# A change to a kernel

A Trainium2 kernel in Tile for eight cores. Each change is traced through the code before it is run; then its result is given, and at the end why.

## The inputs

From the reference program:

~~~python
D_MODEL = 1024
BATCH = 1
SEQ = 1024
DEPTH = 2
N_A = DEPTH // 2
N_B = DEPTH - N_A
CHUNK = 64
LEFT_CHUNKS = 8
BAND = (LEFT_CHUNKS + 1) * CHUNK
PAD = LEFT_CHUNKS * CHUNK
D_RNN = D_MODEL
LRU_BLOCKS = 8
LRU_BW = D_RNN // LRU_BLOCKS
CONV_W = 4
LRU_C = 8.0
N_HEADS = 16
HEAD_DIM = D_MODEL // N_HEADS
MAX_REL = 2 * CHUNK
MIN_REL = -(CHUNK - 1)
NREL = MAX_REL - MIN_REL + 1
D_FF = 4 * D_MODEL
EPS = 1e-6
kernel_name = 'yoco_rglru_chunk_relbias_hybrid'
_drawn_inputs = setup_float32
def setup_float32(seed: int = 0) -> dict:
    key = jax.random.key(0)
    ks = jax.random.split(key, 24)
    f32 = jnp.float32
    def nrm(k, shape, fan_in):
        return jax.random.normal(k, shape, f32) * (fan_in ** -0.5)
    def gain(k, shape):
        return 1.0 + 0.05 * jax.random.normal(k, shape, f32)
    x = jax.random.normal(ks[0], (BATCH, SEQ, D_MODEL), f32)
    a_norm = gain(ks[1], (N_A, D_MODEL))
    a_w_in = nrm(ks[2], (N_A, D_MODEL, 2 * D_RNN), D_MODEL)
    a_conv_w = nrm(ks[3], (N_A, CONV_W, D_RNN), CONV_W)
    a_conv_b = 0.01 * jax.random.normal(ks[4], (N_A, D_RNN), f32)
    a_w_gate = nrm(ks[5], (N_A, LRU_BLOCKS, LRU_BW, 2 * LRU_BW), LRU_BW)
    a_b_gate = 0.01 * jax.random.normal(ks[6], (N_A, LRU_BLOCKS, 2 * LRU_BW), f32)
    u = jax.random.uniform(ks[7], (N_A, D_RNN), f32, 0.9, 0.999)
    base = u ** (1.0 / LRU_C)
    a_lambda = jnp.log(base) - jnp.log1p(-base)
    a_w_out = nrm(ks[8], (N_A, D_RNN, D_MODEL), D_RNN)
    kv_norm = gain(ks[9], (D_MODEL,))
    w_kv = nrm(ks[10], (D_MODEL, 2 * N_HEADS * HEAD_DIM), D_MODEL)
    k_norm = gain(ks[11], (HEAD_DIM,))
    b_norm = gain(ks[12], (N_B, D_MODEL))
    b_w_q = nrm(ks[13], (N_B, D_MODEL, N_HEADS * HEAD_DIM), D_MODEL)
    b_q_norm = gain(ks[14], (N_B, HEAD_DIM))
    b_rel_bias = 0.1 * jax.random.normal(ks[15], (N_B, N_HEADS, NREL), f32)
    b_w_o = nrm(ks[16], (N_B, N_HEADS * HEAD_DIM, D_MODEL), N_HEADS * HEAD_DIM)
    mlp_norm = gain(ks[17], (DEPTH, D_MODEL))
    w_up = nrm(ks[18], (DEPTH, D_MODEL, D_FF), D_MODEL)
    w_down = nrm(ks[19], (DEPTH, D_FF, D_MODEL), D_FF)
    return {'x': x, 'a_norm': a_norm, 'a_w_in': a_w_in, 'a_conv_w': a_conv_w,
            'a_conv_b': a_conv_b, 'a_w_gate': a_w_gate, 'a_b_gate': a_b_gate,
            'a_lambda': a_lambda, 'a_w_out': a_w_out, 'kv_norm': kv_norm, 'w_kv': w_kv,
            'k_norm': k_norm, 'b_norm': b_norm, 'b_w_q': b_w_q, 'b_q_norm': b_q_norm,
            'b_rel_bias': b_rel_bias, 'b_w_o': b_w_o, 'mlp_norm': mlp_norm,
            'w_up': w_up, 'w_down': w_down}
def setup_float32(seed=0):
    import zlib
    import numpy as np
    out = dict(_drawn_inputs(seed))
    spreads = {}
    factors = {'a_b_gate': 8.0,
     'kv_norm': 5.237,
     'k_norm': 8.0,
     'b_norm': 8.0,
     'b_q_norm': 8.0,
     'b_rel_bias': 8.0}
    for name, (base, spread) in spreads.items():
        noise = np.random.default_rng([zlib.crc32(name.encode()), seed]).standard_normal(out[name].shape)
        drawn = base * np.exp(spread * noise) if base else spread * noise
        out[name] = __import__('jax').numpy.asarray(drawn.astype(out[name].dtype))
    for name, factor in factors.items():
        out[name] = (out[name] * factor).astype(out[name].dtype)
    return out
def setup_inputs():
    return {k: jnp.asarray(v).astype(jnp.bfloat16) for k, v in setup_float32(0).items()}
~~~

## The kernel

This version passes the check below.

~~~python
import numpy as np
import concourse.bass as bass
import concourse.tile as tile
from concourse import mybir
from concourse.kernels.custom_comms.operand import get_peer_info
from concourse.libnrt import ArmIdentity
F32 = mybir.dt.float32
F16 = mybir.dt.float16
BF16 = mybir.dt.bfloat16
ACTF = mybir.ActivationFunctionType
ALU = mybir.AluOpType
AX = mybir.AxisListType
ET = mybir.EngineType
ALL = ("core_a", "core_b", "hbm")
EPS = 1e-6
D = 1024
NK = 8
PIECES = [(256 * i, 256 * i + 256) for i in range(4)]
M_GROUPS = [(0, 1), (2, 3), (4, 5), (6,), (7,)]
HS = 64.0
GROUPS = [list(range(8))]
SET_LNEXP = "natural_log_exp_and_others"
SET_TANH = "exp_and_others"
SET_SQRT = "sqrt_and_others"
SET_GELU = "gelu_apprx_tanh_and_others"
PHYS = {ArmIdentity(k, n=128).logical: ArmIdentity(k, n=128).pa for k in range(128)}
def peer_mask(src, dst):
    return get_peer_info(src, dst).peer_dma_mask
def input_shard_spec():
    return {
        "a_conv_w": (None, None, ALL),
        "a_conv_b": (None, ALL),
        "a_w_gate": (None, ALL, None, None),
        "a_b_gate": (None, ALL, None),
        "a_lambda": (None, ALL),
        "b_rel_bias": (None, ALL, None),
        "w_up": (None, None, "hbm"),
        "w_down": (None, "hbm", None),
    }
def kernel(tc: tile.TileContext, ins: dict, outs: list) -> None:
    nc = tc.nc
    out = outs[0]
    V, S, G, T, Y = nc.vector, nc.scalar, nc.gpsimd, nc.tensor, nc.sync
    eye_d = nc.inline_tensor(np.eye(128, dtype=np.float16), name="eye_const")
    bias_scratch = nc.dram_tensor("bias_scratch", [2, 256], F16)
    with (
        tc.sbuf_pool(name="cst", bufs=1) as cst,
        tc.sbuf_pool(name="wp", bufs=11) as wp,
        tc.sbuf_pool(name="act", bufs=1) as act,
        tc.sbuf_pool(name="wk", bufs=3) as wk,
        tc.psum_pool(name="ps", bufs=1) as ps,
        tc.manual_schedule(engines={ET.Activation, ET.DVE, ET.PE}),
    ):
        turn_of = [0]
        def mm1(name="mm1", dt=F32, n=512, tag=None):
            if tag is None:
                tag = ("mm1", "acc")[turn_of[0] % 2]
                turn_of[0] += 1
            return ps.tile([128, n], dt, name=name, tag=tag, bufs=2)
        pb = []
        def wide_pool(first=False):
            if not first:
                pb.pop().__exit__(None, None, None)
            cm = tc.psum_pool(name="pb%d" % turn_of[0], bufs=2, reuse_waits="tile")
            pb[:] = [cm]
            wide[0] = cm.__enter__()
        wide = [None]
        def mm2(name="mm2"):
            return wide[0].tile([128, 1024], F32, name=name, tag="mm2")
        def narrow_pool():
            pb.pop().__exit__(None, None, None)
            cm = tc.psum_pool(name="pn", bufs=4, reuse_waits="tile")
            pb.append(cm)
            wide[0] = cm.__enter__()
        wide_pool(True)
        ghT = act.tile([128, 2, 8, 64], F16, name="ghT")
        xAB0 = act.tile([128, 2, 2, NK, 64], F16, name="xAB0")
        xAB1 = act.tile([128, 2, 2, NK, 64], F16, name="xAB1")
        h1 = act.tile([128, NK, 128], F16, name="h1")
        hid = act.tile([128, 2, 16, 128], F16, name="hid")
        prt0 = act.tile([128, 2, 512], F16, name="prt0")
        prt1 = act.tile([128, 2, 512], F16, name="prt1")
        k_all = act.tile([128, 8, 128], F16, name="k_all")
        q_all = act.tile([128, 8, 128], F16, name="q_all")
        v_all = act.tile([128, 8, 128], F16, name="v_all")
        o_all = act.tile([128, 2, 8, 64], F16, name="o_all")
        outg = [act.tile([128, 8, c1 - c0], BF16, name="outg%d" % i) for i, (c0, c1) in enumerate(PIECES)]
        shared = [ghT, xAB0, xAB1, prt0, prt1, k_all, q_all, v_all, o_all] + outg
        xT = wp.tile([128, NK, 512], BF16, name="xT0", tag="w"), wp.tile([128, NK, 512], BF16, name="xT1", tag="w")
        xTo = act.tile([128, NK, 128], BF16, name="xTo")
        pa_cm = tc.sbuf_pool(name="pa", bufs=1)
        pa = pa_cm.__enter__()
        win = pa.tile([128, 2, NK, 128], BF16, name="win")
        w_in = ins["a_w_in"][0].rearrange("(k p) (h n) -> p h k n", p=128, h=2)
        prowA = cst.tile([8, 128], BF16, name="prowA")
        prowC = cst.tile([8, 128], BF16, name="prowC")
        prow2 = cst.tile([34, 128], BF16, name="prow2")
        eye = cst.tile([128, 128], F16, name="eye")
        wg = pa.tile([128, 256], BF16, name="wg")
        rb = cst.tile([2, 192], BF16, name="rb")
        def rows_of(name):
            ap = ins[name]
            if name == "a_conv_w":
                return ap[0]
            if name == "a_b_gate":
                return ap[0, 0].rearrange("(g p) -> g p", p=128)
            if len(ap.shape) == 1:
                return ap.rearrange("(k p) -> k p", p=128)
            return ap.rearrange("l (k p) -> (l k) p", p=128)
        for t in range(4):
            Y.dma_start_transpose(out=xT[t // 2][:, :, 256 * (t % 2):256 * (t % 2) + 256],
                                  in_=ins["x"][0, 256 * t:256 * t + 256, :])
        G.dma_start(out=eye[:], in_=eye_d[:, :])
        G.dma_start(out=prowA[:], in_=rows_of("a_norm"))
        spid = S.partition_id()
        S.dma_start(out=win[:, 1, :, :], in_=w_in[:, 1, :, bass.ds(spid * 128, 128)])
        row = 0
        for name in ("a_conv_w", "a_conv_b", "a_b_gate", "a_lambda"):
            v = rows_of(name)
            G.dma_start(out=prowC[row:row + v.shape[0], :], in_=v)
            row += v.shape[0]
        G.dma_start(out=wg[:], in_=ins["a_w_gate"][0, 0])
        pid = Y.partition_id()
        Y.dma_start(out=win[:, 0, :, :], in_=w_in[:, 0, :, bass.ds(pid * 128, 128)])
        for h in range(2):
            Y.dma_start_transpose(out=xTo[:, :, 64 * h:64 * h + 64], in_=ins["x"][0, bass.ds(pid * 64 + 512 * h, 64), :])
        with tc.collective(
            replica_groups=GROUPS, sems=20, shared_outs=[t[:] for t in shared]
        ) as cc:
            sems = iter(cc.sems)
            def to_rank0(dst, src):
                sem = next(sems)
                for arm in tc.SwitchCoreId([ET.Pool], n=128):
                    rank = arm.logical % 8
                    root = PHYS[arm.logical - rank]
                    if rank:
                        mask = peer_mask(arm.pa, root)
                        cc.remote_dma(dst[:, rank, :], src, remote_sem=sem, pid=root.pnc, routing_id=root.rid,
                                      dma_engine_mask=mask)
                    else:
                        inc = 0
                        for r in range(1, 8):
                            inc += bin(peer_mask(PHYS[arm.logical + r], root)).count("1")
                        cc.wait_inc(sem, inc, acquire=[dst[:, 1:8, :]])
            def all2all(dst, src):
                sem = next(sems)
                inc = cc.remote_dma_broadcast_einops(dst, src, remote_sem=sem, rearrange="R p S f -> S p R f")
                cc.wait_inc(sem, inc, acquire=[dst])
            def to_peer(dst, src):
                sem = next(sems)
                for arm in tc.SwitchCoreId([ET.Pool], n=128):
                    cc.remote_dma(dst, src, remote_sem=sem, pid=arm.pa.pnc ^ 1, routing_id=arm.pa.rid,
                                  dma_engine_mask=0xFFFF)
                cc.wait_inc(sem, 16, acquire=[dst])
            stream = []
            def after(inst, earlier):
                tc.add_manual_dep(inst.ins, earlier.ins.name,
                                  mybir.DependencyInfo(mybir.DependencyClass.Sync, mybir.DependencyReason.DATA),
                                  reason="weights are loaded between the exchanges")
            def piece(t, ap, gate=None):
                i = Y.dma_start(out=t, in_=ap)
                if gate is not None:
                    after(i, gate)
                if len(stream) >= 2:
                    after(i, stream[-2])
                stream.append(i)
            def chunk(name, ap, gate=None):
                t = wp.tile(list(ap.shape), BF16, name=name, tag="w")
                piece(t[:], ap, gate)
                return t
            def chunks(name, aps, gate=None):
                return [chunk("%s%d" % (name, i), a, gate if i == 0 else None) for i, a in enumerate(aps)]
            def rows4(w):
                r = w.rearrange("(c j p) n -> c p j n", p=128, j=4)
                return [r[i] for i in range(r.shape[0])]
            def colsw(w, n=512):
                r = w.rearrange("(k p) n -> p k n", p=128)
                return [r[:, :, n * i:n * i + n] for i in range(w.shape[1] // n)]
            w_out = chunks("wo_a", rows4(ins["a_w_out"][0]))
            up0 = chunks("up0_", colsw(ins["w_up"][0])[0:1])
            row = 0
            for name in ("mlp_norm", "kv_norm", "b_norm"):
                v = rows_of(name)
                G.dma_start(out=prow2[row:row + v.shape[0], :], in_=v)
                row += v.shape[0]
            for v in (ins["k_norm"].rearrange("(o p) -> o p", o=1), ins["b_q_norm"][:, :]):
                for h in range(2):
                    G.dma_start(out=prow2[row:row + 1, 64 * h:64 * h + 64], in_=v)
                row += 1
            G.dma_start(out=rb[:], in_=ins["b_rel_bias"][0])
            epsc = cst.tile([128, 4], F32, name="epsc")
            V.memset(epsc[:, 0:1], EPS)
            V.memset(epsc[:, 1:2], EPS / HS)
            ones = cst.tile([128, 128], F16, name="ones")
            V.memset(ones[:], 1.0)
            onesD = cst.tile([128, 128], BF16, name="onesD")
            V.memset(onesD[:], 1.0 / D)
            bones = cst.tile([128, 128], BF16, name="bones")
            V.memset(bones[:], 0.0)
            V.memset(bones[0:64, 0:64], 1.0)
            V.memset(bones[64:128, 64:128], 1.0)
            rx = cst.tile([2, 256], F16, name="rx")
            V.memset(rx[:], 0.0)
            recp = pa.tile([128, 3 + D], F16, name="recp")
            V.memset(recp[:, 0:3], 0.0)
            winS = pa.tile([128, 2, NK, 128], F16, name="winS")
            cdg = pa.tile([128, 4, 128], BF16, name="cdg")
            gm = pa.tile([128, D], F16, name="gm")
            rsb = pa.tile([128, D], F32, name="rsb")
            cv = pa.tile([128, D], F16, name="cv")
            tr = pa.tile([128, D], F32, name="tr")
            ti = pa.tile([128, D], F32, name="ti")
            aa = pa.tile([128, D], F32, name="aa")
            th = tr
            hh = pa.tile([128, D], F32, name="hh")
            a2 = hh
            gl = pa.tile([128, D], F16, name="gl")
            gh = pa.tile([128, D], F16, name="gh")
            halves = [slice(0, 512), slice(512, 1024)]
            S.preload_act_table_set(SET_LNEXP)
            eyeD = cst.tile([128, 128], F32, name="eyeD")
            V.tensor_scalar(out=eyeD[:], in0=eye[:], scalar1=1.0 / D, scalar2=None, op0=ALU.mult)
            an_b = cst.tile([128, NK], BF16, name="an_b")
            def win_scale(eng, h, k0, k1):
                eng.tensor_tensor(out=winS[:, h, k0:k1], in0=win[:, h, k0:k1],
                                  in1=an_b[:, k0:k1].unsqueeze(2).to_broadcast([128, k1 - k0, 128]), op=ALU.mult)
            def gram(h, p=None, cs_=range(4)):
                p = mm1("gram") if p is None else p
                for c in cs_:
                    cs = slice(128 * c, 128 * c + 128)
                    for k in range(NK):
                        T.matmul(p[:, cs], lhsT=xT[h][:, k, cs], rhs=xT[h][:, k, cs],
                                 start=(k == 0), stop=(k == NK - 1), skip_group_check=True)
                return p
            def gram_diag(h, p):
                V.tensor_tensor(out=gm[:, halves[h]].rearrange("p (c t) -> p c t", c=4),
                                in0=p[:].rearrange("p (c t) -> p c t", c=4),
                                in1=eyeD[:].unsqueeze(1).to_broadcast([128, 4, 128]), op=ALU.mult)
            def row_rstd(h):
                sl = halves[h]
                p = mm1("msq")
                T.matmul(p[:], lhsT=ones[:], rhs=gm[:, sl], start=True, stop=True)
                S.activation(out=rsb[:, sl], in_=p[:], func=ACTF.Ln, bias=epsc[:, 0:1])
                S.activation(out=rsb[:, sl], in_=rsb[:, sl], func=ACTF.Exp, scale=-0.5)
            def proj_in(p, h, part, ks):
                for k in ks:
                    T.matmul(p[:], lhsT=winS[:, part, k, :], rhs=xT[h][:, k, :], start=(k == 0), stop=(k == NK - 1))
            def rec_evac(h, p, a=0, w=512):
                V.tensor_tensor(out=recp[:, 3 + 512 * h + a:3 + 512 * h + a + w], in0=p[:, a:a + w],
                                in1=rsb[:, 512 * h + a:512 * h + a + w], op=ALU.mult)
            def conv(h, a=0, w=512):
                p = mm1("cv%d" % h)
                s0 = 512 * h + a
                for k in range(4):
                    T.matmul(p[:, 0:w], lhsT=cdg[:, k, :], rhs=recp[:, s0 + k:s0 + k + w],
                             start=(k == 0), stop=(k == 3))
                V.tensor_scalar(out=cv[:, s0:s0 + w], in0=p[:, 0:w], scalar1=cb, scalar2=None, op0=ALU.add)
            def gates(h):
                p = mm2("gt%d" % h)
                for g in range(2):
                    T.matmul(p[:, 512 * g:512 * g + 512], lhsT=wg[:, 128 * g:128 * g + 128], rhs=cv[:, halves[h]],
                             start=True, stop=True)
                return p
            def gate_act(h, pg):
                sl = halves[h]
                S.activation(out=tr[:, sl], in_=pg[:, 0:512], func=ACTF.Tanh, scale=0.5, bias=hbg[:, 0:1])
                S.activation(out=aa[:, sl], in_=tr[:, sl], func=ACTF.Exp, scale=nk4[:], bias=nk4[:])
                S.activation(out=th[:, sl], in_=tr[:, sl], func=ACTF.Tanh, scale=k4[:], bias=k4[:])
                S.activation(out=ti[:, sl], in_=pg[:, 512:1024], func=ACTF.Tanh, scale=0.5, bias=hbg[:, 1:2])
            def decay(h):
                sl = halves[h]
                V.tensor_tensor(out=a2[:, sl], in0=aa[:, sl], in1=aa[:, sl], op=ALU.mult)
                V.scalar_tensor_tensor(out=th[:, sl], in0=a2[:, sl], scalar=1.0, in1=th[:, sl], op0=ALU.add, op1=ALU.mult)
            def drive(h):
                sl = halves[h]
                V.scalar_tensor_tensor(out=ti[:, sl], in0=ti[:, sl], scalar=1.0, in1=cv[:, sl], op0=ALU.add, op1=ALU.mult)
            def warm_up(n):
                p = mm1("warm")
                for _ in range(n):
                    T.matmul(p[:], lhsT=ones[:], rhs=ones[:].unsqueeze(1).to_broadcast([128, 4, 128]), start=True, stop=True)
            warm_up(8)
            g0 = gram(0, None, range(2))
            pp = mm1("ppA")
            T.matmul(pp[:, 0:8], lhsT=prowA[:], rhs=eye[0:8, 0:8], start=True, stop=True)
            V.tensor_copy(out=an_b[:], in_=pp[:, 0:8])
            warm_up(5)
            win_scale(V, 1, 0, 8)
            gram(0, g0, range(2, 4))
            gram_diag(0, g0)
            pp = mm1("ppC")
            T.matmul(pp[:, 0:8], lhsT=prowC[:], rhs=eye[0:8, 0:8], start=True, stop=True)
            pc = cst.tile([128, 8], F32, name="pc")
            V.tensor_copy(out=pc[:], in_=pp[:, 0:8])
            cw, cb, bg, lam = pc[:, 0:4], pc[:, 4:5], pc[:, 5:7], pc[:, 7:8]
            lt = cst.tile([128, 8], F32, name="lt")
            S.activation(out=lt[:, 0:1], in_=lam, func=ACTF.Abs)
            S.activation(out=lt[:, 1:2], in_=lt[:, 0:1], func=ACTF.Exp, scale=-1.0)
            V.tensor_scalar(out=lt[:, 2:3], in0=lt[:, 1:2], scalar1=1.0, scalar2=None, op0=ALU.add)
            S.activation(out=lt[:, 3:4], in_=lt[:, 2:3], func=ACTF.Ln)
            V.tensor_scalar(out=lt[:, 3:4], in0=lt[:, 3:4], scalar1=1e-30, scalar2=None, op0=ALU.add)
            V.tensor_scalar(out=lt[:, 2:3], in0=lt[:, 2:3], scalar1=-1.0, scalar2=1e-30, op0=ALU.add, op1=ALU.add)
            V.reciprocal(out=lt[:, 2:3], in_=lt[:, 2:3])
            V.tensor_tensor(out=lt[:, 3:4], in0=lt[:, 3:4], in1=lt[:, 2:3], op=ALU.mult)
            V.tensor_tensor(out=lt[:, 3:4], in0=lt[:, 3:4], in1=lt[:, 1:2], op=ALU.mult)
            V.tensor_scalar(out=lt[:, 4:5], in0=lam, scalar1=-1.0, scalar2=0.0, op0=ALU.mult, op1=ALU.max)
            V.tensor_tensor(out=lt[:, 4:5], in0=lt[:, 4:5], in1=lt[:, 3:4], op=ALU.add)
            k4 = cst.tile([128, 1], F32, name="k4")
            nk4 = cst.tile([128, 1], F32, name="nk4")
            V.tensor_scalar(out=k4[:], in0=lt[:, 4:5], scalar1=4.0, scalar2=None, op0=ALU.mult)
            V.tensor_scalar(out=nk4[:], in0=lt[:, 4:5], scalar1=-4.0, scalar2=None, op0=ALU.mult)
            r0 = mm1("rec0")
            proj_in(r0, 0, 1, range(0, 5))
            row_rstd(0)
            proj_in(r0, 0, 1, range(5, NK))
            for k in range(4):
                V.tensor_scalar(out=cdg[:, k, :], in0=eye[:], scalar1=cw[:, k:k + 1], scalar2=None, op0=ALU.mult)
            hbg = cst.tile([128, 2], F32, name="hbg")
            V.tensor_scalar(out=hbg[:], in0=bg, scalar1=0.5, scalar2=None, op0=ALU.mult)
            g1 = gram(1)
            rec_evac(0, r0)
            gram_diag(1, g1)
            conv(0)
            win_scale(V, 0, 0, 8)
            row_rstd(1)
            S.preload_act_table_set(SET_TANH)
            r1 = mm1("rec1")
            proj_in(r1, 1, 1, range(0, NK))
            pg0 = gates(0)
            gate_act(0, pg0)
            rec_evac(1, r1, 0, 256)
            rec_evac(1, r1, 256, 256)
            gp0 = mm1("gate0")
            proj_in(gp0, 0, 0, range(0, 1))
            conv(1, 0, 256)
            conv(1, 256, 256)
            proj_in(gp0, 0, 0, range(1, 4))
            pg1 = gates(1)
            proj_in(gp0, 0, 0, range(4, NK))
            gp1 = mm1("gate1")
            proj_in(gp1, 1, 0, range(NK))
            def keep_warm(rhs, n):
                p = mm1("warm")
                for _ in range(n):
                    T.matmul(p[:], lhsT=eye[:], rhs=rhs, start=True, stop=True)
            def gate_in(h, p):
                V.tensor_tensor(out=gl[:, halves[h]], in0=p[:], in1=rsb[:, halves[h]], op=ALU.mult)
            def scan(h):
                sl = halves[h]
                V.tensor_tensor(out=ti[:, sl], in0=th[:, sl], in1=ti[:, sl], op=ALU.mult)
                V.tensor_tensor_scan(out=hh[:, sl], data0=aa[:, sl], data1=ti[:, sl],
                                     initial=0.0 if h == 0 else hcar[:], op0=ALU.mult, op1=ALU.add)
            def sqrt(h):
                S.preload_act_table_set(SET_SQRT)
                S.activation(out=th[:, halves[h]], in_=th[:, halves[h]], func=ACTF.Sqrt, scale=0.25)
                S.preload_act_table_set(SET_GELU)
            def gated(h):
                sl = halves[h]
                S.activation(out=gl[:, sl], in_=gl[:, sl], func=ACTF.Gelu_apprx_tanh)
                c0, c1, c2 = 512 * h, 512 * h + 192, 512 * h + 512
                G.tensor_tensor(out=gh[:, c0:c1], in0=hh[:, c0:c1], in1=gl[:, c0:c1], op=ALU.mult)
                return V.tensor_tensor(out=gh[:, c1:c2], in0=hh[:, c1:c2], in1=gl[:, c1:c2], op=ALU.mult)
            sent = [None]
            def out_proj(w, src, res, dst, xAB, gain, h, eng):
                t = slice(64 * h, 64 * h + 64)
                for g in range(2):
                    ms = slice(4 * g, 4 * g + 4)
                    p = mm1("op")
                    for j in range(4):
                        m = 4 * g + j
                        for s in range(8):
                            T.matmul(p[:, 64 * j:64 * j + 64], lhsT=w[s // 4][:, s % 4, 128 * m:128 * m + 128],
                                     rhs=src[:, h, s, :], start=(s == 0), stop=(s == 7), skip_group_check=True)
                    yield
                    V.tensor_tensor(out=dst[:, ms, t], in0=p[:, 0:256].rearrange("p (m t) -> p m t", m=4),
                                    in1=res[:, ms, t], op=ALU.add)
                    sent[0] = eng.tensor_tensor(out=xAB[:, h, 0, ms, :], in0=dst[:, ms, t],
                                    in1=gain[:, ms].unsqueeze(2).to_broadcast([128, 4, 64]), op=ALU.mult)
                    yield
                to_peer(xAB[:, h, 1].rearrange("p k t -> p (k t)"), xAB[:, h, 0].rearrange("p k t -> p (k t)"))
            def k_outer(p, n, ks, lhsT, rhs, w=128, last=True):
                for i, k in enumerate(ks):
                    for j in range(n):
                        T.matmul(p[:, w * j:w * j + w], lhsT=lhsT(j, k), rhs=rhs(k), start=(i == 0 and j == 0),
                                 stop=(last and i == len(ks) - 1), skip_group_check=True)
            def mlp_up(up, xAB, h, j, r=None, dve=True):
                p = mm1("up")
                n = 2 if r is None else 1
                rs = slice(0, 2) if r is None else slice(r, r + 1)
                k_outer(p, 4, range(NK), lambda f, k: up[j][:, k, 128 * f:128 * f + 128],
                        lambda k: xAB[:, h, rs, k, :], w=64 * n)
                o = hid[:, rs, 4 * j:4 * j + 4, 64 * h:64 * h + 64].rearrange("p r f t -> p f r t")
                r_ = wk.tile([128, 512], F16, name="relu", tag="relu")
                i_ = S.activation(out=r_[:, 0:256 * n], in_=p[:, 0:256 * n], func=ACTF.Relu)
                rv = r_[:, 0:256 * n].rearrange("p (f r t) -> p f r t", f=4, r=n)
                (V if dve else G).tensor_tensor(out=o, in0=rv, in1=rv, op=ALU.mult)
                return i_
            def run(*gens):
                for g in gens:
                    for _ in g:
                        pass
            decay(0)
            drive(0)
            gate_in(0, gp0)
            sqrt(0)
            scan(0)
            hcar = pa.tile([128, 1], F32, name="hcar")
            V.tensor_copy(out=hcar[:], in_=hh[:, 511:512])
            g0_ = gated(0)
            S.preload_act_table_set(SET_TANH)
            pp = mm1("pp2")
            T.matmul(pp[:, 0:34], lhsT=prow2[:], rhs=eye[0:34, 0:34], start=True, stop=True)
            pc2 = cst.tile([128, 34], F32, name="pc2")
            V.tensor_copy(out=pc2[:], in_=pp[:, 0:34])
            kvn, bn, gkq = pc2[:, 16:24], pc2[:, 24:32], pc2[:, 32:34]
            mn = cst.tile([128, 16], F32, name="mn")
            V.tensor_scalar(out=mn[:], in0=pc2[:, 0:16], scalar1=HS ** -0.5, scalar2=None, op0=ALU.mult)
            gate_in(1, gp1)
            gate_act(1, pg1)
            keep_warm(cv[:, 0:512], 9)
            all2all(ghT[:, 0], gh[:, halves[0]].rearrange("p (s t) -> p s t", s=8))
            up0.append(chunk("up0_1", colsw(ins["w_up"][0])[1], g0_))
            w_up2 = colsw(ins["w_up"][0])[2]
            t_up2 = wp.tile(list(w_up2.shape), BF16, name="up0_2", tag="w")
            up0.append(t_up2)
            piece(t_up2[:, 0:4, :], w_up2[:, 0:4, :])
            op0 = out_proj(w_out, ghT, xTo, h1, xAB0, mn, 0, G)
            next(op0)
            next(op0)
            next(op0)
            V.tensor_tensor(out=a2[:, halves[1]], in0=aa[:, halves[1]], in1=aa[:, halves[1]], op=ALU.mult)
            next(op0)
            V.scalar_tensor_tensor(out=th[:, halves[1]], in0=a2[:, halves[1]], scalar=1.0, in1=th[:, halves[1]],
                                   op0=ALU.add, op1=ALU.mult)
            drive(1)
            run(op0)
            piece(t_up2[:, 4:8, :], w_up2[:, 4:8, :], sent[0])
            sqrt(1)
            scan(1)
            g1_ = gated(1)
            S.preload_act_table_set(SET_LNEXP)
            all2all(ghT[:, 1], gh[:, halves[1]].rearrange("p (s t) -> p s t", s=8))
            up0.append(chunk("up0_3", colsw(ins["w_up"][0])[3], g1_))
            pa_cm.__exit__(None, None, None)
            late_cm = tc.sbuf_pool(name="late", bufs=1, reuse_waits="tile")
            late = late_cm.__enter__()
            def gain_mul(m, o, i_, g):
                if m % 2 == 0:
                    S.activation(out=o, in_=i_, func=ACTF.Copy, scale=g)
                else:
                    V.tensor_scalar(out=o, in0=i_, scalar1=g, scalar2=None, op0=ALU.mult)
            def squares(hT, name, eng):
                sq = late.tile([128, NK, 128], BF16, name="sq_" + name, tag="sqh")
                for a, b in ((0, 4), (4, 6), (6, 8)):
                    eng.tensor_tensor(out=sq[:, a:b, :], in0=hT[:, a:b, :], in1=hT[:, a:b, :], op=ALU.mult)
                return sq
            def meansq_row(sq):
                p = mm1("ms")
                for k in range(NK):
                    T.matmul(p[:, 0:128], lhsT=onesD[:], rhs=sq[:, k, :], start=(k == 0), stop=(k == NK - 1))
                return p
            def meansq_col(sq):
                p = mm1("msc")
                for k in range(NK):
                    T.matmul(p[:, 0:1], lhsT=sq[:, k, :], rhs=onesD[:, 0:1], start=(k == 0), stop=(k == NK - 1))
                return p
            def mlp_scale(p, n):
                s = late.tile([128, 128], F32, name="msc", tag="msc")
                S.activation(out=s[:, 0:n], in_=p[:, 0:n], func=ACTF.Ln, scale=1.0 / HS, bias=epsc[:, 1:2])
                S.activation(out=s[:, 0:n], in_=s[:, 0:n], func=ACTF.Exp, scale=-1.0)
                return s
            mlp_up(up0, xAB0, 0, 0, 0)
            mlp_up(up0, xAB0, 0, 1, 0)
            mlp_up(up0, xAB0, 0, 0, 1)
            mlp_up(up0, xAB0, 0, 1, 1)
            run(out_proj(w_out, ghT, xTo, h1, xAB0, mn, 1, V))
            gates_at = {"mlp0": sent[0]}
            sqh = squares(h1, "h1", V)
            mlp_up(up0, xAB0, 0, 2)
            rfar = cst.tile([2, 1], F32, name="rfar")
            V.tensor_copy(out=rfar[:], in_=rb[:, 191:192])
            V.tensor_scalar(out=rx[:, 0:192], in0=rb[:], scalar1=rfar[:], scalar2=None, op0=ALU.subtract)
            G.dma_start(out=bias_scratch[:, :], in_=rx[:])
            brev = cst.tile([128, 192], F16, name="brev")
            for h in range(2):
                src = bias_scratch[h:h + 1, :]
                ov = bass.AP(src.tensor, src.offset, [[1, 64], [1, 192]])
                G.dma_start(out=brev[64 * h:64 * h + 64, :], in_=ov)
            mlp_up(up0, xAB0, 1, 0, 0)
            mlp_up(up0, xAB0, 1, 1, 0)
            st = {}
            st["s"] = mlp_scale(meansq_row(sqh), 128)
            mlp_up(up0, xAB0, 1, 0, 1)
            mlp_up(up0, xAB0, 1, 1, 1)
            mlp_up(up0, xAB0, 1, 2)
            mlp_up(up0, xAB0, 0, 3)
            mlp_up(up0, xAB0, 1, 3)
            dn0 = chunks("dn0_", rows4(ins["w_down"][0]), gates_at["mlp0"])
            wkv = chunks("wkv", colsw(ins["w_kv"]))
            wq = chunks("wq", colsw(ins["b_w_q"][0]))
            wo = chunks("wo_b", rows4(ins["b_w_o"][0]))
            qbd = late.tile([128, 16, 128], F16, name="qbd")
            obd = late.tile([128, 16, 128], F16, name="obd")
            Pbuf = late.tile([128, 6, 640], F16, name="Pbuf")
            for t in (qbd, obd, Pbuf):
                V.memset(t[:], 0.0)
            snd = late.tile([128, 2, 512], F16, name="snd", tag="snd", bufs=2)
            def dn_w(m, f):
                return dn0[f // 4][:, f % 4, 128 * m:128 * m + 128]
            for n in range(2):
                pB = mm1("dnB")
                k_outer(pB, 4, range(16), lambda j, f: dn_w(4 * n + j, f), lambda f: hid[:, 1, f, :])
                S.activation(out=snd[:, n, :], in_=pB[:], func=ACTF.Copy)
                to_peer(prt0[:, n, :], snd[:, n, :])
            hp = late.tile([128, NK, 128], F32, name="hp", tag="hp")
            for n in range(2):
                V.tensor_tensor(out=hp[:, 4 * n:4 * n + 4, :], in0=prt0[:, n, :].rearrange("p (m t) -> p m t", m=4),
                                in1=st["s"][:].unsqueeze(1).to_broadcast([128, 4, 128]), op=ALU.mult)
                V.tensor_tensor(out=hp[:, 4 * n:4 * n + 4, :], in0=hp[:, 4 * n:4 * n + 4, :],
                                in1=h1[:, 4 * n:4 * n + 4, :], op=ALU.add)
            h2 = late.tile([128, NK, 128], F16, name="h2")
            hk = late.tile([128, NK, 128], F16, name="hk")
            hq = late.tile([128, NK, 128], F16, name="hq")
            sc = st["s"]
            for ms in M_GROUPS:
                n = len(ms)
                pA = mm1("dnA")
                for j, m in enumerate(ms):
                    o = pA[:, 128 * j:128 * j + 128]
                    for f in range(16):
                        T.matmul(o, lhsT=dn_w(m, f), rhs=hid[:, 0, f, :], start=(f == 0), stop=(f == 15), skip_group_check=True)
                t = wk.tile([128, 2, 128], F32, name="mo", tag="mo")
                V.tensor_tensor(out=t[:, 0:n, :], in0=pA[:, 0:128 * n].rearrange("p (m t) -> p m t", m=n),
                                in1=sc[:].unsqueeze(1).to_broadcast([128, n, 128]), op=ALU.mult)
                V.tensor_tensor(out=h2[:, ms[0]:ms[0] + n, :], in0=t[:, 0:n, :], in1=hp[:, ms[0]:ms[0] + n, :], op=ALU.add)
                for m in ms:
                    gain_mul(m, hk[:, m, :], h2[:, m, :], kvn[:, m:m + 1])
            for m in range(NK):
                gain_mul(m, hq[:, m, :], h2[:, m, :], bn[:, m:m + 1])
            sq2 = squares(h2, "h2", G)
            Q_PARTS = [(0, 4), (4, 6), (6, 8)]
            def proj_T(hx, w, name, parts, mid):
                ps_ = []
                for i, (m0, m1) in enumerate(parts):
                    p = mm1(name)
                    ps_.append(p)
                    for q in range(4):
                        for k in (2 * q, 2 * q + 1):
                            for m in range(m0, m1):
                                T.matmul(p[:, 128 * (m - m0):128 * (m - m0) + 128],
                                         lhsT=w[m // 4][:, k, 128 * (m % 4):128 * (m % 4) + 128], rhs=hx[:, k, :],
                                         start=(k == 0 and m == m0), stop=(k == NK - 1), skip_group_check=True)
                        mid(i, q, ps_)
                return ps_
            def add_eps(sq, n):
                V.tensor_tensor(out=sq[:], in0=sq[:], in1=ebc[:].unsqueeze(1).to_broadcast([128, n, 128]), op=ALU.add)
            def head_sq(p, name, i, n, eps=False):
                sq = late.tile([128, n, 128], BF16, name="sq" + name, tag="sqn%d" % i)
                S.activation(out=sq[:].rearrange("p s t -> p (s t)"), in_=p[:, 0:128 * n], func=ACTF.Square)
                if eps:
                    add_eps(sq, n)
                return sq
            def head_norm(p, sq, dst, gcol, m0, m1, pe_eps=False):
                n = m1 - m0
                pn = mm2("hn")[:, 0:128 * n]
                T.matmul(pn, lhsT=bones[:], rhs=sq[:], start=True, stop=not pe_eps)
                if pe_eps:
                    T.matmul(pn, lhsT=bones[:], rhs=ebc[:].unsqueeze(1).to_broadcast([128, n, 128]), start=False, stop=True)
                r = wk.tile([128, 512], F32, name="hr", tag="hr", bufs=2)
                S.activation(out=r[:, 0:128 * n], in_=pn, func=ACTF.Ln)
                S.activation(out=r[:, 0:128 * n], in_=r[:, 0:128 * n], func=ACTF.Exp, scale=-0.5)
                V.scalar_tensor_tensor(out=dst[:, m0:m1, :].rearrange("p s t -> p (s t)"),
                                       in0=p[:, 0:128 * n], scalar=gk[:, gcol:gcol + 1], in1=r[:, 0:128 * n],
                                       op0=ALU.mult, op1=ALU.mult)
            bias = cst.tile([128, 192], F16, name="bias")
            V.tensor_copy(out=bias[:], in_=brev[:, ::-1])
            eye2 = cst.tile([128, 64], F16, name="eye2")
            V.tensor_tensor(out=eye2[:], in0=eye[:, 0:64], in1=eye[:, 64:128], op=ALU.add)
            gk = cst.tile([128, 2], F32, name="gk")
            V.tensor_scalar(out=gk[:, 0:1], in0=gkq[:, 0:1], scalar1=8.0, scalar2=None, op0=ALU.mult)
            V.tensor_copy(out=gk[:, 1:2], in_=gkq[:, 1:2])
            ks = late.tile([128, 8, 128], F16, name="ks")
            qs = late.tile([128, 8, 128], F16, name="qs")
            vs = late.tile([128, 8, 128], F16, name="vs")
            ebc = late.tile([128, 128], BF16, name="ebc")
            rstd = late.tile([128, 1], F32, name="rstd")
            def spread_q():
                for g in range(4):
                    for h in range(2):
                        (V if g < 2 else G).tensor_copy(
                            out=qbd[64 * h:64 * h + 64, 4 * g:4 * g + 4, 64 * h:64 * h + 64],
                            in_=q_all[64 * h:64 * h + 64, 4 * (g % 2):4 * (g % 2) + 4, 64 * (g // 2):64 * (g // 2) + 64])
            sqk, sqq = [], []
            pm = mm2("ms")
            def row_stats():
                for k in range(NK):
                    T.matmul(pm[:, 0:128], lhsT=onesD[:], rhs=sq2[:, k, :], start=(k == 0), stop=(k == NK - 1))
                for k in range(NK):
                    T.matmul(pm[:, 512:513], lhsT=sq2[:, k, :], rhs=onesD[:, 0:1], start=(k == 0), stop=(k == NK - 1))
                V.tensor_scalar(out=ebc[:], in0=pm[:, 0:128], scalar1=EPS, scalar2=EPS * EPS, op0=ALU.mult, op1=ALU.add)
            def k_mid(n, q, p):
                if q == 3:
                    sqk.append(head_sq(p[n], "k", n, 4, eps=(n == 1)))
                if (n, q) == (1, 1):
                    row_stats()
                    add_eps(sqk[0], 4)
            kp = proj_T(hk, wkv[0:2], "kp", [(0, 4), (4, 8)], k_mid)
            def q_mid(n, q, p):
                if (n, q) in ((0, 0), (0, 2)):
                    head_norm(kp[q // 2], sqk[q // 2], ks, 0, 2 * q, 2 * q + 4)
                    if q == 2:
                        all2all(k_all[:], ks[:])
                if q == 3:
                    sqq.append(head_sq(p[n], "q", n, Q_PARTS[n][1] - Q_PARTS[n][0]))
                if (n, q) == (2, 1):
                    head_norm(p[0], sqq[0], qs, 1, 0, 4, pe_eps=True)
            qp = proj_T(hq, wq, "qp", Q_PARTS, q_mid)
            for n in range(2):
                vp = mm1("vp")
                for k in range(NK):
                    T.matmul(vp[:], lhsT=hk[:, k, :], rhs=wkv[2 + n][:, k, :], start=(k == 0), stop=(k == NK - 1))
                    if (n, k) == (0, 1):
                        head_norm(qp[1], sqq[1], qs, 1, 4, 6, pe_eps=True)
                    if (n, k) == (0, 3):
                        head_norm(qp[2], sqq[2], qs, 1, 6, 8, pe_eps=True)
                        all2all(q_all[:], qs[:])
                        S.activation(out=rstd[:], in_=pm[:, 512:513], func=ACTF.Ln, bias=epsc[:, 0:1])
                        S.activation(out=rstd[:], in_=rstd[:], func=ACTF.Exp, scale=-0.5)
                if n == 1:
                    spread_q()
                S.activation(out=vs[:, 4 * n:4 * n + 4, :].rearrange("p s t -> p (s t)"), in_=vp[:], func=ACTF.Copy,
                             scale=rstd[:])
            all2all(v_all[:], vs[:])
            v2 = late.tile([128, 8, 130], F16, name="v2")
            V.memset(v2[:, :, 128:130], 1.0)
            def spread_v():
                vv = v_all[:].rearrange("p (b j) f -> p j b f", j=2)
                for hf, j, eng in ((0, 0, V), (0, 1, V), (1, 0, G), (1, 1, G)):
                    eng.tensor_copy(out=v2[64 * j:64 * j + 64, 4 * hf:4 * hf + 4, 0:128], in_=vv[64 * hf:64 * hf + 64, j, :, :])
            oT = late.tile([128, 16, 64], F16, name="oT")
            spans = []
            for c in range(16):
                m = c // 2
                bs = max(0, m - 4)
                spans.append((bs, m - bs + 1, (max(0, c - 8) - 2 * bs) * 64, (c + 1 - 2 * bs) * 64))
            O_GROUPS = {0: 3, 3: 3, 6: 2, 8: 3, 11: 3, 14: 2}
            PT_DVE = (0, 1, 2, 3, 5, 7, 9, 11, 13, 14)
            Ps, PTs, ops = {}, {}, {}
            def scores(c):
                bs, nb, lo, hi = spans[c]
                if c == 0:
                    narrow_pool()
                if c == 8:
                    wide_pool()
                sp = wide[0].tile([128, 512], F32, name="sp", tag="sp") if c < 8 else mm2("sp")
                b0 = max(hi - 192, lo)
                half = 64 * (8 - 2 * bs)
                for (x0, x1) in ((lo, min(hi, 512)), (512, hi)):
                    if x1 <= x0:
                        continue
                    y0 = max(x0, b0)
                    parts = [(a, b) for a, b in ((x0, min(x1, half)), (max(x0, half), x1)) if a < b]
                    for i, (a, b) in enumerate(parts):
                        ca, cb_ = 2 * bs + a // 64, 2 * bs + b // 64
                        hf = ca // 8
                        T.matmul(sp[:, a:b], lhsT=qbd[:, c, :], rhs=k_all[:, ca - 8 * hf:cb_ - 8 * hf, 64 * hf:64 * hf + 64],
                                 start=(i == 0), stop=(y0 >= x1 and i == len(parts) - 1), skip_group_check=True)
                    if y0 < x1:
                        T.matmul(sp[:, y0:x1], lhsT=eye[:], rhs=bias[:, 192 - (hi - y0):192 - (hi - x1)],
                                 start=False, stop=True, skip_group_check=True)
                nm = wk.tile([128, 1], F32, name="nm", tag="nm", bufs=4)
                V.tensor_reduce(out=nm[:], in_=sp[:, lo:hi], axis=AX.X, op=ALU.max, negate=True)
                P = Pbuf[:, c // 2 % 2 + (0 if c % 2 == 0 else 2 if c < 9 else 4), :]
                e = S.activation(out=P[:, lo:hi], in_=sp[:, lo:hi], func=ACTF.Exp, bias=nm[:])
                if c == 0:
                    gates_at["attn"] = e
                Ps[c] = P
            def transposes(c):
                bs, nb, lo, hi = spans[c]
                P = Ps[c]
                pt = mm1("pt", F16, 1024, tag="mm1")
                for b in range(nb):
                    T.transpose(pt[:, 128 * b:128 * b + 128], P[:, 128 * b:128 * b + 128], eye[:])
                PT = wk.tile([128, 640], F16, name="PT", tag="PT", bufs=4)
                if c in PT_DVE:
                    V.tensor_copy(out=PT[:, 0:128 * nb], in_=pt[:, 0:128 * nb])
                else:
                    S.activation(out=PT[:, 0:128 * nb], in_=pt[:, 0:128 * nb], func=ACTF.Copy)
                PTs[c] = PT
            def weighted(c):
                bs, nb, lo, hi = spans[c]
                if c in O_GROUPS:
                    ops[0] = mm1("op", tag="acc"), c, O_GROUPS[c]
                op, c0, n = ops[0]
                for b in range(nb):
                    T.matmul(op[:, 129 * (c - c0):129 * (c - c0) + 129], lhsT=PTs[c][:, 128 * b:128 * b + 128],
                             rhs=v2[:, bs + b, 0:129], start=(b == 0), stop=(b == nb - 1), skip_group_check=True)
                if c == c0 + n - 1:
                    ov = op[:, 0:129 * n].rearrange("p (c t) -> p c t", c=n)
                    sm = wk.tile([128, 3], F32, name="sm", tag="sm")
                    V.reciprocal(out=sm[:, 0:n], in_=ov[:, :, 128])
                    for h in range(2):
                        rows = slice(64 * h, 64 * h + 64)
                        V.tensor_tensor(out=obd[rows, c0:c + 1, rows], in0=ov[rows, :, rows],
                                        in1=sm[rows, 0:n].unsqueeze(2).to_broadcast([64, n, 64]), op=ALU.mult)
            def turn(c0, n):
                p = mm1("ot", tag="acc")
                for c in range(n):
                    T.matmul(p[:, 64 * c:64 * c + 64], lhsT=obd[:, c0 + c, :], rhs=eye2[:], start=True, stop=True,
                             skip_group_check=True)
                return S.activation(out=oT[:, c0:c0 + n, :], in_=p[:, 0:64 * n].rearrange("p (c t) -> p c t", c=n), func=ACTF.Copy)
            h3 = h1
            def send_first():
                e = turn(0, 8)
                all2all(o_all[:, 0], oT[:, 0:8, :])
                dn1.append(chunk("dn1_0", w_dn1[0], e))
            dn1, w_dn1 = [], rows4(ins["w_down"][1])
            op1 = out_proj(wo, o_all, h2, h3, xAB1, mn[:, 8:16], 0, V)
            up1 = []
            extra = {
                "loads": lambda: up1.extend(chunks("up1_", colsw(ins["w_up"][1]), gates_at["attn"])),
                "send": send_first,
                "op": lambda: (next(op1), next(op1), next(op1)),
                "op2": lambda: (run(op1), dn1.append(chunk("dn1_1", w_dn1[1], sent[0]))),
                "up0": lambda: mlp_up(up1, xAB1, 0, 0, 0, False),
                "up1": lambda: mlp_up(up1, xAB1, 0, 1, 0, False),
                "v": spread_v,
            }
            ORDER = """S0 loads S1 S2 S3 T0 S4 T1 S5 T2 v S6 T3 S7 T4 W0 W1 S8 T5 W2 S9 T6 W3 W4 S10 T7 W5 S11 T8 W6 S12 T9 W7 S13 T10 W8 S14 send T11 W9 S15 T12 W10 op op2 T13 W11 W12 up0 T14 T15 W13 up1 W14
                       W15"""
            steps = {"S": scores, "T": transposes, "W": weighted}
            for o in ORDER.split():
                if o in extra:
                    extra[o]()
                else:
                    steps[o[0]](int(o[1:]))
            mlp_up(up1, xAB1, 0, 0, 1, False)
            e = turn(8, 8)
            all2all(o_all[:, 1], oT[:, 8:16, :])
            dn1.append(chunk("dn1_2", w_dn1[2], e))
            mlp_up(up1, xAB1, 0, 1, 1)
            mlp_up(up1, xAB1, 0, 2)
            run(out_proj(wo, o_all, h2, h3, xAB1, mn[:, 8:16], 1, V))
            dn1.append(chunk("dn1_3", w_dn1[3], sent[0]))
            sq3 = squares(h3, "h3", V)
            mlp_up(up1, xAB1, 0, 3)
            mlp_up(up1, xAB1, 1, 0, 0)
            mlp_up(up1, xAB1, 1, 1, 0)
            res = late.tile([128, D], F16, name="res")
            st["c"] = mlp_scale(meansq_col(sq3), 1)
            pr = mm2("res")
            for k in range(NK):
                T.matmul(pr[:, 128 * k:128 * k + 128], lhsT=h3[:, k, :], rhs=eye[:], start=True, stop=True,
                         skip_group_check=True)
            S.activation(out=res[:], in_=pr[:], func=ACTF.Copy)
            mlp_up(up1, xAB1, 1, 0, 1)
            mlp_up(up1, xAB1, 1, 1, 1)
            mlp_up(up1, xAB1, 1, 2)
            mlp_up(up1, xAB1, 1, 3)
            snd = late.tile([128, 2, 512], F16, name="snd", tag="snd", bufs=2)
            pBs = [mm1("dnB") for n in range(2)]
            for fs in (range(12), range(12, 16)):
                for n in range(2):
                    for f in fs:
                        T.matmul(pBs[n][:], lhsT=hid[:, 1, f, :], rhs=dn1[f // 4][:, f % 4, 512 * n:512 * n + 512],
                                 start=(f == 0), stop=(f == 15))
            for n in range(2):
                S.activation(out=snd[:, n, :], in_=pBs[n][:], func=ACTF.Copy)
                to_peer(prt1[:, n, :], snd[:, n, :])
            res2 = late.tile([128, NK, 128], F32, name="res2", tag="hp")[:].rearrange("p m t -> p (m t)")
            for n in range(2):
                cs = slice(512 * n, 512 * n + 512)
                V.scalar_tensor_tensor(out=res2[:, cs], in0=prt1[:, n, :], scalar=st["c"][:, 0:1], in1=res[:, cs],
                                       op0=ALU.mult, op1=ALU.add)
            for n, (c0, c1) in enumerate(PIECES):
                p = mm1("dnA")
                w = c1 - c0
                for f in range(16):
                    T.matmul(p[:, 0:w], lhsT=hid[:, 0, f, :], rhs=dn1[f // 4][:, f % 4, c0:c1], start=(f == 0), stop=(f == 15))
                V.scalar_tensor_tensor(out=outg[n][:, 0, :], in0=p[:, 0:w], scalar=st["c"][:, 0:1],
                                       in1=res2[:, c0:c1], op0=ALU.mult, op1=ALU.add)
                to_rank0(outg[n], outg[n][:, 0, :])
                with tc.If(pid == 0):
                    for h in range(2):
                        Y.dma_start(out=out[0][512 * h:512 * h + 512, c0:c1].rearrange("(r p) f -> p r f", p=64),
                                    in_=outg[n][64 * h:64 * h + 64])
            pb.pop().__exit__(None, None, None)
            late_cm.__exit__(None, None, None)
~~~

## The check

Each version is built for the chip and then run in the instruction-level simulator with its race detector on. The run must end, and the outputs must be finite and agree with the reference within bounds. A version can fail by a data race, a semaphore race, a deadlock, NaN or inf, wrong values, a read of memory that it has not written, or a refusal by the build. The simulator fills memory that was never written with NaN and refuses most reads of bytes that still belong to an earlier tile. Tile gives a tile its slot at its first write; tiles of one tag take their slots in the order in which the code first writes them, while other ready work may be reordered; a deadlock over slots is found when the kernel is built.

## Change 1, to the kernel above

~~~diff
--- before.py
+++ after.py
@@ -49,30 +49,20 @@
         tc.sbuf_pool(name="act", bufs=1) as act,
         tc.sbuf_pool(name="wk", bufs=3) as wk,
         tc.psum_pool(name="ps", bufs=1) as ps,
+        tc.psum_pool(name="pb", bufs=1) as pb,
         tc.manual_schedule(engines={ET.Activation, ET.DVE, ET.PE}),
     ):
-        turn_of = [0]
+        turn_of = [0, 0, 0]
         def mm1(name="mm1", dt=F32, n=512, tag=None):
             if tag is None:
                 tag = ("mm1", "acc")[turn_of[0] % 2]
                 turn_of[0] += 1
             return ps.tile([128, n], dt, name=name, tag=tag, bufs=2)
-        pb = []
-        def wide_pool(first=False):
-            if not first:
-                pb.pop().__exit__(None, None, None)
-            cm = tc.psum_pool(name="pb%d" % turn_of[0], bufs=2, reuse_waits="tile")
-            pb[:] = [cm]
-            wide[0] = cm.__enter__()
-        wide = [None]
-        def mm2(name="mm2"):
-            return wide[0].tile([128, 1024], F32, name=name, tag="mm2")
-        def narrow_pool():
-            pb.pop().__exit__(None, None, None)
-            cm = tc.psum_pool(name="pn", bufs=4, reuse_waits="tile")
-            pb.append(cm)
-            wide[0] = cm.__enter__()
-        wide_pool(True)
+        def mm2(name="mm2", i=None):
+            turn_of[1] = turn_of[1] + 1 if i is None else i
+            return pb.tile([128, 1024], F32, name=name, offset=4096 * (turn_of[1] % 2))
+        def mm_bank(i, name):
+            return pb.tile([128, 512], F32, name=name, offset=2048 * i)
         ghT = act.tile([128, 2, 8, 64], F16, name="ghT")
         xAB0 = act.tile([128, 2, 2, NK, 64], F16, name="xAB0")
         xAB1 = act.tile([128, 2, 2, NK, 64], F16, name="xAB1")
@@ -561,7 +551,8 @@
                 return sq
             def head_norm(p, sq, dst, gcol, m0, m1, pe_eps=False):
                 n = m1 - m0
-                pn = mm2("hn")[:, 0:128 * n]
+                turn_of[2] += 1
+                pn = mm_bank(2 + turn_of[2] % 2, "hn")[:, 0:128 * n]
                 T.matmul(pn, lhsT=bones[:], rhs=sq[:], start=True, stop=not pe_eps)
                 if pe_eps:
                     T.matmul(pn, lhsT=bones[:], rhs=ebc[:].unsqueeze(1).to_broadcast([128, n, 128]), start=False, stop=True)
@@ -590,7 +581,7 @@
                             out=qbd[64 * h:64 * h + 64, 4 * g:4 * g + 4, 64 * h:64 * h + 64],
                             in_=q_all[64 * h:64 * h + 64, 4 * (g % 2):4 * (g % 2) + 4, 64 * (g // 2):64 * (g // 2) + 64])
             sqk, sqq = [], []
-            pm = mm2("ms")
+            pm = mm2("ms", 0)
             def row_stats():
                 for k in range(NK):
                     T.matmul(pm[:, 0:128], lhsT=onesD[:], rhs=sq2[:, k, :], start=(k == 0), stop=(k == NK - 1))
@@ -647,11 +638,7 @@
             Ps, PTs, ops = {}, {}, {}
             def scores(c):
                 bs, nb, lo, hi = spans[c]
-                if c == 0:
-                    narrow_pool()
-                if c == 8:
-                    wide_pool()
-                sp = wide[0].tile([128, 512], F32, name="sp", tag="sp") if c < 8 else mm2("sp")
+                sp = mm_bank(c % 4, "sp") if c < 8 else mm2("sp", c)
                 b0 = max(hi - 192, lo)
                 half = 64 * (8 - 2 * bs)
                 for (x0, x1) in ((lo, min(hi, 512)), (512, hi)):
@@ -783,5 +770,4 @@
                     for h in range(2):
                         Y.dma_start(out=out[0][512 * h:512 * h + 512, c0:c1].rearrange("(r p) f -> p r f", p=64),
                                     in_=outg[n][64 * h:64 * h + 64])
-            pb.pop().__exit__(None, None, None)
             late_cm.__exit__(None, None, None)
~~~

### Trace

1. The hunks in order.
   - Pool list: adds `tc.psum_pool(name="pb", bufs=1) as pb`, open for the whole kernel.
   - Helpers: `turn_of` gets three counters. `wide_pool`, `narrow_pool`, `wide` and `reuse_waits="tile"` for PSUM go. `mm2` returns a [128, 1024] F32 tile at `offset=4096 * (turn_of[1] % 2)`. `mm_bank` returns [128, 512] F32 at `offset=2048 * i`.
   - `head_norm`: `pn` moves from a two-bank `mm2` tile to one bank, 2 or 3 of `pb`.
   - `pm = mm2("ms", 0)`: pinned to offset 0, banks 0 and 1.
   - `scores`: `mm_bank(c % 4, "sp")` for c < 8, `mm2("sp", c)` from 8 on.
   - End: the final `pb.pop().__exit__` goes.
   - No semaphore or SBUF buffer is touched.

2. Space. `ps` has tags "mm1" and "acc", two buffers each of 512 F32 = 2048 bytes, so 4 banks. The F16 tile of 1024 elements is also 2048 bytes. `pb` reaches at most 4096 + 4096 = 8192 bytes (`mm2`) and 2048 * 3 + 2048 = 8192 (`mm_bank`), so 4 banks. The sum is 16384 bytes per partition, exactly the 8 banks of 2 KiB that the Trainium skill's PSUM page gives. This fits if an offset sets the address outright, as the argument reads. How the pool treats names or tags with an offset is not printed.

3. Names. Are any removed names still used? `wide[0]` stood in `wide_pool`, `mm2`, `narrow_pool` and `scores`; the two pool helpers are gone and the other two are rewritten. `wide_pool()` and `narrow_pool()` calls stood in the helper block and `scores`; both are gone. `pb.pop()` at the end is gone, which matters because `pb` is now a pool. Inside `mm2`, `turn_of[1] = turn_of[1] + 1 if i is None else i` parses as a conditional value, and item assignment to a closed-over list is legal. No name dangles.

4. Early `mm2` trips. `gates(0)` takes counter 1, offset 4096: banks 2 and 3. `gates(1)` takes 2, offset 0: banks 0 and 1. Their readers are `gate_act(0, pg0)` and `gate_act(1, pg1)` on ScalarE. The matmuls write `p[:, 512 * g:512 * g + 512]`, one bank per g, each with `start=True, stop=True`. The two tiles do not overlap, so `pg1` may be live for a long time without blocking anything.

5. `pm` against head tiles. `pm` gets its slot at its first write in `row_stats`, called at `(n, q) == (1, 1)` of the K projection, long after `gate_act(1, pg1)` in both PE and ScalarE order. Its row result is in columns 0:128 of bank 0 and its column result in column 512, bank 1, so a `start` on one does not clear the other. Its last reader is `S.activation(out=rstd[:], in_=pm[:, 512:513], ...)`. Could a head tile fall into banks 0 or 1 meanwhile? `turn_of[2]` runs 1, 2, 3, 4, 5, giving `2 + turn_of[2] % 2` = 3, 2, 3, 2, 3. All five avoid `pm`. Width is at most 128 * 4 = 512 F32, one bank; the `pe_eps` pair accumulates into that same range with `start` only on the first.

6. Deadlock at head tiles. The third call (bank 3) replaces the first. The first is read only by the Ln into `r`, after which Exp and the VectorE multiply use SBUF `r` and `p`. That Ln precedes the later PE write in code order and needs only earlier PE work. The fourth against the second and the fifth against the third work likewise; each PE wait points backwards.

7. Scores, c < 8. S0 takes bank 0, S1 bank 1, S2 bank 2, S3 bank 3, S4 bank 0 and so on to S7 in bank 3. S0 must follow the `rstd` Ln on `pm`; S1 as well, in bank 1. That Ln is issued before the V copy of n = 1 and before S0. S2 replaces the fourth head tile (bank 2), S3 the fifth (bank 3); both Ln reads are earlier. S4 needs S0's `tensor_reduce` and Exp finished; they are issued before T0, which already consumes `P`. For c = 7: bs 0, nb 4, lo 0, hi 512, so the tile of 512 columns is just filled. `(512, hi)` is skipped by `x1 <= x0`.

8. Scores, c >= 8. S8 takes offset 0, banks 0 and 1, overlapping S4 and S5. S9 takes offset 4096, overlapping S6 and S7. S10 repeats S8's place, and S15 takes offset 4096. S8 stands after "S7 T4 W0 W1"; the readers of S4 and S5 are Exp and reduce, both issued earlier on ScalarE and VectorE. At S9 the readers of S6 and S7 were issued too. No reader needs the PE instruction that waits for it, so no cycle arises. hi for c = 8 is 576 with lo 0: columns cross into the second bank, and the loop splits at 512 with a `start` on each side.

9. Are overlapping tiles of different shapes ordered at all, once `reuse_waits="tile"` is gone? That option belonged to pools that closed and handed their bytes to a new pool. Here one pool stays open, and the changed places are all tiles of this pool at declared addresses. Every access is through a Tile tile, with releases depending on all accessors. The Trainium skill's PSUM page says that two engines in one bank and quadrant collide, reads included, so a wait is needed at S4 over S0 and at S8 over S4 and S5. The printed lines give the scheduler the address and all accessors. The code that turns them into waits is not printed, so this remains the residual risk, not a demonstrated fault.

10. Inside one score tile, VectorE's `tensor_reduce` and ScalarE's Exp read the same bank, but Exp takes `bias=nm[:]` and so follows the reduce. No pair there is loose.

11. Tail. After S15, `turn_of[1]` is 15; `mm2("res")` makes it 16, offset 0, over S14, whose Exp is long past. `res` writes 8 blocks of 128 columns, each `start=True, stop=True`, four per bank; nothing accumulates, so bit clearing does no harm. Its reader is one Copy. `late_cm` then exits, and `pb` closes with the outer `with`; `late` is SBUF, so this order does not tie PSUM.

12. Weighing. Banks, widths, accumulation starts and issue order all agree at each trip, and no wait points forwards. The riskiest new access is S8's write over two one-bank tiles at offset 0; it is closed by the readers of S4 and S5 standing earlier in order, with Tile's accessor-based release expected to cover the shared addresses. The forecast is a pass, with some doubt about how pinned offsets are handled.

Verdict before the run: it passes the check (chance of passing: 77 in 100).

### Result

The version passed the check.

## Why change 1 passed

A near version deadlocked:

~~~text
concourse.bass_interp.DeadlockException: Deadlock detected!
Tile hn_2048 (needed by I-2049, InstMatmult from kernel.py::555) is waiting for a slot of tag 'offset=4096 bytes=4096 bufs=1 align_bytes=32' of pool 'pb' (bufs=1); all of that tag's slots are held by ms_1927.
If the tiles on a line above must be live at the same time, raise bufs= for their tag or give some of them another tag.
If tiles on the same bytes must be live at the same time, give one of them other bytes, for example with offset= or a larger ring window.
Core 0, ins I-2051, InstActivation from kernel.py::559 deadlocked waiting for instruction I-2049, InstMatmult from kernel.py::555 to complete in instruction I-2051
[cut]
~~~

From that version to this one:

~~~diff
--- before.py
+++ after.py
@@ -53,5 +53,5 @@
         tc.manual_schedule(engines={ET.Activation, ET.DVE, ET.PE}),
     ):
-        turn_of = [0, 0]
+        turn_of = [0, 0, 0]
         def mm1(name="mm1", dt=F32, n=512, tag=None):
             if tag is None:
@@ -59,6 +59,6 @@
                 turn_of[0] += 1
             return ps.tile([128, n], dt, name=name, tag=tag, bufs=2)
-        def mm2(name="mm2"):
-            turn_of[1] += 1
+        def mm2(name="mm2", i=None):
+            turn_of[1] = turn_of[1] + 1 if i is None else i
             return pb.tile([128, 1024], F32, name=name, offset=4096 * (turn_of[1] % 2))
         def mm_bank(i, name):
@@ -552,5 +552,6 @@
             def head_norm(p, sq, dst, gcol, m0, m1, pe_eps=False):
                 n = m1 - m0
-                pn = mm2("hn")[:, 0:128 * n]
+                turn_of[2] += 1
+                pn = mm_bank(2 + turn_of[2] % 2, "hn")[:, 0:128 * n]
                 T.matmul(pn, lhsT=bones[:], rhs=sq[:], start=True, stop=not pe_eps)
                 if pe_eps:
@@ -581,5 +582,5 @@
                             in_=q_all[64 * h:64 * h + 64, 4 * (g % 2):4 * (g % 2) + 4, 64 * (g // 2):64 * (g // 2) + 64])
             sqk, sqq = [], []
-            pm = mm2("ms")
+            pm = mm2("ms", 0)
             def row_stats():
                 for k in range(NK):
@@ -638,5 +639,5 @@
             def scores(c):
                 bs, nb, lo, hi = spans[c]
-                sp = mm_bank((c + 2) % 4, "sp") if c < 8 else mm2("sp")
+                sp = mm_bank(c % 4, "sp") if c < 8 else mm2("sp", c)
                 b0 = max(hi - 192, lo)
                 half = 64 * (8 - 2 * bs)
~~~

The riskiest place is `pm`. `row_stats` writes it at `(n, q) == (1, 1)` of the K projection, but its last reader, the `rstd` Ln on `pm[:, 512:513]`, is issued only at `(n, k) == (0, 3)` of the V projection, after all five `head_norm` calls. No head tile may use its bytes until then. `pm = mm2("ms", 0)` holds bytes 0 to 4095; `mm_bank(2 + turn_of[2] % 2, "hn")` gives banks 3, 2, 3, 2, 3, bytes 4096 to 8191.

In the near version one counter alternated: `gates` took 1 and 2, `pm` 3 (offset 4096), the first head tile 4 (offset 0), the second 5 (offset 4096). The message says `hn_2048` waits for the offset 4096 slot held by `ms_1927`; by the count it is the second K head tile. ScalarE's I-2051 waits for matmul I-2049. The engines run under `tc.manual_schedule`, so the `rstd` Ln that would free `pm` stands behind I-2051: a cycle.

The deciding rule comes from the message: a tile on held bytes waits for its holder. The code gives the order. The near version's scores line comes later; the message does not blame it.

The trace in hindsight. Step 5 decided it: `pm` in banks 0 and 1, five head tiles in 3, 2, 3, 2, 3. Step 6 closes the rotation among head tiles.

The first two head tiles also land on the banks of `pg0`, which no step names; its readers in `gate_act(0, pg0)` are issued long before. Step 2, on how offset tiles are tagged, and step 9, on waits between overlapping tiles of different sizes, rested on unprinted pool code. The pass settles both for this build and simulator only; a chip run is not run.

To carry over. When PSUM tiles are given fixed offsets under a manual schedule, list each tile's last reader in issue order and check that no tile first written after it takes the same bytes if that reader stands behind work that needs the new tile, as the late `rstd` read of `pm` showed.
